# A change to a kernel

A Trainium2 kernel in Tile. Each change is traced through the code before it is run; then its result is given, and at the end why.

## The inputs

From the reference program:

~~~python
D_MODEL = 1024
BATCH = 1
SEQ = 512
DEPTH = 1
CTX_LEN = 256
GRID_W = 64
H_A = 8
DK_A = 128
DV_A = 128
W_A = H_A * DV_A
QKV_A = 2 * H_A * DK_A + W_A
CONV_W = 5
H_B = 4
DQK_B = 128
DV_B = 256
W_B = H_B * DV_B
CHUNK = 64
EPS = 1e-6
COL_NAMES = ('a_q', 'a_k', 'a_v', 'a_z', 'a_beta', 'a_alpha',
             'b_q', 'b_k', 'b_v', 'b_o', 'b_z', 'b_i', 'b_f',
             'g_a', 'g_b')
COL_SIZES = (H_A * DK_A, H_A * DK_A, W_A, W_A, 2 * H_A, 2 * H_A,
             H_B * DQK_B, H_B * DQK_B, W_B, W_B, W_B, 2 * H_B, 2 * H_B,
             D_MODEL, D_MODEL)
COL_OFFSETS = tuple(int(o) for o in np.cumsum(COL_SIZES)[:-1])
N_COLS = int(sum(COL_SIZES))
kernel_name = 'hybrid_deltanet_mlstm_prefix_dit'
_drawn_inputs = setup_inputs
def setup_inputs(seed: int = 0) -> dict:
    key = jax.random.key(seed)
    ks = jax.random.split(key, 20)
    f32 = jnp.float32
    def nrm(k, shape, s):
        return jax.random.normal(k, shape, f32) * s
    x = nrm(ks[0], (BATCH, SEQ, D_MODEL), 1.0)
    c = nrm(ks[1], (BATCH, D_MODEL), 1.0)
    ctx = nrm(ks[2], (BATCH, CTX_LEN, D_MODEL), 1.0)
    c_ctx = nrm(ks[3], (D_MODEL,), 1.0)
    ada_w = nrm(ks[4], (DEPTH, D_MODEL, 3 * D_MODEL), 0.5 * D_MODEL ** -0.5)
    ada_b = nrm(ks[5], (DEPTH, 3 * D_MODEL), 0.02)
    norm_g = 1.0 + nrm(ks[6], (DEPTH, D_MODEL), 0.02)
    w_in = nrm(ks[7], (DEPTH, D_MODEL, N_COLS), D_MODEL ** -0.5)
    conv_w = nrm(ks[8], (DEPTH, CONV_W, QKV_A), CONV_W ** -0.5)
    a_log = jnp.log(jax.random.uniform(ks[9], (DEPTH, 2, H_A), f32, 1.0, 16.0))
    dt = jnp.exp(jax.random.uniform(ks[10], (DEPTH, 2, H_A), f32,
                                    math.log(1e-3), math.log(1e-1)))
    dt_bias = dt + jnp.log(-jnp.expm1(-dt))
    norm_a_g = 1.0 + nrm(ks[11], (DEPTH, DV_A), 0.02)
    i_bias = nrm(ks[12], (DEPTH, 2, H_B), 0.1)
    f_bias = jnp.linspace(3.0, 6.0, H_B, dtype=f32) + nrm(ks[13], (DEPTH, 2, H_B), 0.1)
    norm_b_g = 1.0 + nrm(ks[14], (DEPTH, DV_B), 0.02)
    w_pa = nrm(ks[15], (DEPTH, W_A, D_MODEL), W_A ** -0.5)
    w_pb = nrm(ks[16], (DEPTH, W_B, D_MODEL), W_B ** -0.5)
    w_out = nrm(ks[17], (DEPTH, D_MODEL, D_MODEL), D_MODEL ** -0.5)
    final_g = 1.0 + nrm(ks[18], (D_MODEL,), 0.02)
    return {'x': x, 'c': c, 'ctx': ctx, 'c_ctx': c_ctx, 'ada_w': ada_w, 'ada_b': ada_b,
            'norm_g': norm_g, 'w_in': w_in, 'conv_w': conv_w, 'a_log': a_log,
            'dt_bias': dt_bias, 'norm_a_g': norm_a_g, 'i_bias': i_bias, 'f_bias': f_bias,
            'norm_b_g': norm_b_g, 'w_pa': w_pa, 'w_pb': w_pb, 'w_out': w_out,
            'final_g': final_g}
def setup_inputs(seed=0):
    import zlib
    import numpy as np
    out = dict(_drawn_inputs(seed))
    spreads = {}
    factors = {'c_ctx': 3.429,
     'ada_b': 4.939,
     'norm_g': 8.0,
     'a_log': 2.745,
     'norm_a_g': 25.98,
     'i_bias': 33.117,
     'norm_b_g': 41.47,
     'final_g': 8.394}
    for name, (base, spread) in spreads.items():
        noise = np.random.default_rng([zlib.crc32(name.encode()), seed]).standard_normal(out[name].shape)
        drawn = base * np.exp(spread * noise) if base else spread * noise
        out[name] = __import__('jax').numpy.asarray(drawn.astype(out[name].dtype))
    for name, factor in factors.items():
        out[name] = (out[name] * factor).astype(out[name].dtype)
    return out
~~~

## The kernel

This version passes the check below. Parts that the changes do not touch are left out, as marked.

~~~python
from contextlib import ExitStack
import concourse.bass as bass
import concourse.tile as tile
from concourse import mybir
from concourse.masks import make_identity
F32 = mybir.dt.float32
F32R = mybir.dt.float32r
AF = mybir.ActivationFunctionType
ALU = mybir.AluOpType
P = 128
D = 1024
KT = D // P
T = 512
TC = 256
TT = T + TC
NCH = TT // P
NCC = TC // P
NLC = T // P
GW = 64
GR = T // GW
HA = 8
HB = 4
DVB = 256
EPS = 1e-6
O_AQ, O_AK, O_AV, O_AZ, O_AB = 0, 1024, 2048, 3072, 4096
O_BQ, O_BK, O_BV, O_BO, O_BZ, O_BI = 4128, 4640, 5152, 6176, 7200, 8224
O_GA, O_GB = 8240, 9264
SEG = TC + 4
CW = TT + 4
def conv_col(ch):
    return ch * P if ch < NCC else SEG + (ch - NCC) * P
def hybrid(tc, x, c, ctx_in, c_ctx, ada_w, ada_b, norm_g, w_in, conv_w, a_log, dt_bias,
           norm_a_g, i_bias, f_bias, norm_b_g, w_pa, w_pb, w_out, final_g, out, dbg=None):
    nc = tc.nc
    es = ExitStack()
    const = es.enter_context(tc.tile_pool(name="const", bufs=1))
    hpool = es.enter_context(tc.tile_pool(name="hpool", bufs=1))
    wpool = es.enter_context(tc.tile_pool(name="wpool", bufs=2))
    dram = es.enter_context(tc.tile_pool(name="dram", bufs=1, space=bass.MemoryType.DRAM))
    ps_d = es.enter_context(tc.tile_pool(name="ps_d", bufs=3, space=bass.MemoryType.PSUM))
    ps_m = es.enter_context(tc.tile_pool(name="ps_m", bufs=4, space=bass.MemoryType.PSUM))
    ps_o = es.enter_context(tc.tile_pool(name="ps_o", bufs=1, space=bass.MemoryType.PSUM))
    def dump(name, t):
        if dbg and name in dbg:
            nc.sync.dma_start(dbg[name], t)
    def psd():
        return ps_d.tile([P, 512], F32, tag="d", name="psd")
    def psm():
        return ps_m.tile([P, 512], F32, tag="m", name="psm")
    def bc(ap, shape):
        return ap.broadcast_to(shape)
    def select(o, i, n, keep_ge):
        s = 1 if keep_ge else -1
        nc.gpsimd.affine_select(out=o, in_=i, pattern=[[0, n], [s, P]], compare_op=ALU.is_ge,
                                fill=0.0, base=0, channel_multiplier=-s)
    ident = const.tile([P, P], F32, name="ident")
    make_identity(nc, ident)
    ones = const.tile([P, P], F32, name="ones")
    nc.vector.memset(ones, 1.0)
    m_le = const.tile([P, P], F32, name="m_le")
    m_ge = const.tile([P, P], F32, name="m_ge")
    m_gt = const.tile([P, P], F32, name="m_gt")
    m_lt = const.tile([P, P], F32, name="m_lt")
    m_first = const.tile([P, P], F32, name="m_first")
    m_last = const.tile([P, P], F32, name="m_last")
    for m, st, base, cm, op in ((m_le, 1, 0, -1, ALU.is_ge), (m_ge, -1, 0, 1, ALU.is_ge),
                                (m_gt, -1, 0, 1, ALU.is_gt), (m_lt, 1, 0, -1, ALU.is_gt),
                                (m_first, 0, 0, 1, ALU.is_equal), (m_last, 0, 1 - P, 1, ALU.is_equal)):
        nc.gpsimd.affine_select(out=m, in_=ones, pattern=[[st, P]], compare_op=op, fill=0.0,
                                base=base, channel_multiplier=cm)
    neg1 = const.tile([P, P], F32, name="neg1")
    neg2 = const.tile([P, P], F32, name="neg2")
# ... lines 73 to 78 left out
    cpow = const.tile([P, 2], F32, name="cpow")
    nc.vector.memset(cpow[:, 0:1], -0.5)
    nc.vector.memset(cpow[:, 1:2], 0.5)
    hh = hpool.tile([P, KT, TT], F32R, name="hh")
    hl = hpool.tile([P, KT, TT], F32R, name="hl")
    xperm = x.rearrange("(r w) d -> w r d", w=GW)
    operm = out.rearrange("(r w) d -> w r d", w=GW)
    prm = const.tile([P, 51], F32, name="prm")
    cwt = const.tile([P, 120], F32, name="cwt")
    gbias = const.tile([P, 48], F32, name="gbias")
    alog = const.tile([P, 16], F32, name="alog")
    GS = const.tile([P, KT, 2], F32, name="GS")
    SH = const.tile([P, KT, 2], F32, name="SH")
    gate_row = const.tile([1, D], F32, name="gate_row")
    st = ExitStack()
    sp = st.enter_context(tc.tile_pool(name="start", bufs=1))
    prow = sp.tile([51, P], F32, name="prow")
    for r0, n, src in ((0, 24, ada_b[0].rearrange("(r p) -> r p", p=P)), (24, 8, norm_g[0].rearrange("(r p) -> r p", p=P)),
                       (32, 8, c[0].rearrange("(r p) -> r p", p=P)), (40, 8, c_ctx.rearrange("(r p) -> r p", p=P)),
                       (48, 1, norm_a_g), (49, 2, norm_b_g[0].rearrange("(r p) -> r p", p=P))):
        nc.sync.dma_start(prow[r0:r0 + n, :], src)
    xts = []
    xview = [xperm[16 * i:16 * i + 16] for i in range(NLC)] + [ctx_in[P * i:P * i + P, :] for i in range(NCC)]
    tok0 = [TC + P * i for i in range(NLC)] + [P * i for i in range(NCC)]
    for i in range(NCH):
        t = sp.tile([P, D], F32, name=f"xt{i}")
# ... lines 105 to 109 left out
    def load_ada(b):
        for k2 in range(4):
            t = wpool.tile([P, 2, 512], F32, tag="raw", name="ada_t", bufs=3)
            nc.sync.dma_start(t, adr[:, 2 * k2:2 * k2 + 2, b:b + 512])
            ada_t[b, k2] = t
    crow = sp.tile([120, P], F32, name="crow")
    nc.sync.dma_start(crow, conv_w[0].rearrange("k (r p) -> (k r) p", p=P))
    nc.vector.memset(gbias[:, 0:16], 0.0)
    for c0, n, src in ((16, 16, dt_bias), (32, 8, i_bias), (40, 8, f_bias)):
# ... lines 119 to 126 left out
    sc = sp.tile([P, KT, 2], F32, name="sc")
    nc.scalar.activation(sc, prm[:, 32:48].rearrange("p (s k) -> p k s", s=2), AF.Silu)
    norm_a = prm[:, 48:49]
    ss = sp.tile([P, NCH], F32, name="ss")
    rs = sp.tile([P, NCH], F32, name="rs")
    junk = sp.tile([P, D], F32, name="junk")
    xn = sp.tile([P, KT, TT], F32, name="xn")
    dg = []
    for i in range(NCH):
# ... lines 136 to 138 left out
        g = sp.tile([P, P], F32, name=f"dg{i}")
# ... lines 140 to 148 left out
    for bi, b in enumerate(ada_blocks):
        load_ada(b)
        pa = psd()
        for kt in range(KT):
            nc.tensor.matmul(pa[0:2, :], sc[:, kt, :], ada_t[b, kt // 2][:, kt % 2, :], start=kt == 0, stop=kt == KT - 1)
        row = sp.tile([2, 512], F32, tag="arow", name="arow", bufs=2)
# ... lines 155 to 166 left out
        else:
            g1 = sp.tile([P, 4, 2], F32, tag="g1", name="g1", bufs=2)
# ... lines 169 to 171 left out
            for kt in range(k0, k0 + 4):
                for s, t0, t1 in ((0, TC, TT), (1, 0, TC)):
                    xs = xn[:, kt, t0:t1]
                    nc.scalar.activation(hh[:, kt, t0:t1], xs, AF.Identity, bias=SH[:, kt, s:s + 1], scale=GS[:, kt, s:s + 1])
                    nc.vector.tensor_scalar(xs, xs, GS[:, kt, s:s + 1], SH[:, kt, s:s + 1], op0=ALU.mult, op1=ALU.add)
                    nc.vector.tensor_tensor(hl[:, kt, t0:t1], xs, hh[:, kt, t0:t1].bitcast(F32), op=ALU.subtract)
                dump(f"h{kt}", xn[:, kt, :])
    def load_w(src, c0, n=P):
        raw = wpool.tile([P, KT, n], F32, tag="raw", name="raw", bufs=3)
        nc.sync.dma_start(raw, src[:, c0:c0 + n].rearrange("(kt p) n -> p kt n", p=P))
        wh = wpool.tile([P, KT, n], F32R, tag="wh", name="wh")
        nc.scalar.copy(wh, raw)
        wl = wpool.tile([P, KT, n], F32R, tag="wl", name="wl")
        nc.vector.tensor_tensor(wl, raw, wh.bitcast(F32), op=ALU.subtract)
        return wh, wl
    win = w_in[0]
    def dense_ch(w, rh, rl, t0, t1):
        wh, wl = w
        ps = psd()
        o = ps[:, 0:t1 - t0]
        for kt in range(KT):
            nc.tensor.matmul(o, wh[:, kt, :], rh[:, kt, t0:t1], start=kt == 0, stop=False)
            nc.tensor.matmul(o, wh[:, kt, :], rl[:, kt, t0:t1], start=False, stop=False)
            nc.tensor.matmul(o, wl[:, kt, :], rh[:, kt, t0:t1], start=False, stop=kt == KT - 1)
        return o
    gcol = const.tile([P, NCH, 32], F32, name="gcol")
    EGC = const.tile([P, NCH, 16], F32, name="EGC")
    NEGC = const.tile([P, NCH, 16], F32, name="NEGC")
    EKD = const.tile([P, NCH, 16], F32, name="EKD")
    EGL = const.tile([P, NCH, 16], F32, name="EGL")
    KW = const.tile([P, NCH, 8], F32, name="KW")
    BB = const.tile([P, NCH, 8], F32, name="BB")
    EM = const.tile([P, NCH, 8], F32, name="EM")
    SCL = const.tile([P, NCH, 8], F32, name="SCL")
    rows_d = dram.tile([32, T], F32, name="rows_d")
    wg = sp.tile([P, KT, 48], F32, name="wg")
# ... lines 208 to 210 left out
    wg2 = sp.tile([P, KT, 96], F32R, name="wg2")
    nc.scalar.copy(wg2[:, :, 0:48], wg)
    nc.vector.tensor_tensor(wg2[:, :, 48:96], wg, wg2[:, :, 0:48].bitcast(F32), op=ALU.subtract)
    GT = sp.tile([P, NCH, 48], F32, name="GT")
    for half in range(2):
# ... lines 216 to 229 left out
    X = sp.tile([P, NCH, 24], F32, name="X")
    nc.vector.tensor_copy(X[:, :, 0:16], GT[:, :, 16:32])
    nc.vector.tensor_scalar(X[:, :, 16:24], GT[:, :, 40:48], -1.0, None, op0=ALU.mult)
    E = sp.tile([P, NCH, 24], F32, name="E")
    nc.vector.scalar_tensor_tensor(E, X, -1.0, X, op0=ALU.mult, op1=ALU.max)
    nc.scalar.activation(E, E, AF.Exp, scale=-1.0)
    S1 = sp.tile([P, NCH, 24], F32, name="S1")
    S2 = sp.tile([P, NCH, 24], F32, name="S2")
# ... lines 238 to 241 left out
    Q = sp.tile([P, NCH, 24], F32, name="Q")
# ... lines 243 to 247 left out
    SPX = sp.tile([P, NCH, 24], F32, name="SPX")
    nc.vector.scalar_tensor_tensor(SPX, Q, 2.0, X, op0=ALU.mult, op1=ALU.add)
    ea = sp.tile([P, 16], F32, name="ea")
    nc.scalar.activation(ea, alog, AF.Exp)
    nc.vector.tensor_scalar(ea, ea, -1.0, None, op0=ALU.mult)
    PKA = sp.tile([P, NCH, 96], F32, name="PKA")
    PKB = sp.tile([P, NCH, 96], F32, name="PKB")
    LF = sp.tile([P, NCH, 8], F32, name="LF")
# ... lines 256 to 264 left out
    RA = sp.tile([96, TT], F32, name="RA")
    RB = sp.tile([96, TT], F32, name="RB")
    MR = sp.tile([96, TT], F32, name="MR")
    nc.vector.memset(MR, 0.0)
    for pk, rr in ((PKA, RA), (PKB, RB)):
        for half in range(2):
# ... lines 271 to 281 left out
    MC = sp.tile([P, NCH, 8], F32, name="MC")
    for half in range(2):
# ... lines 284 to 287 left out
        sl = slice(3 * half, 3 * half + 3)
# ... lines 289 to 291 left out
    GG = sp.tile([P, 2, NCH, 8], F32, name="GG")
    L2 = sp.tile([P, 2, NCH, 4], F32, name="L2")
    M2 = sp.tile([P, 2, NCH, 4], F32, name="M2")
    for d in range(2):
        nc.vector.tensor_copy(GG[:, d], gcol[:, :, 8 * d:8 * d + 8])
        nc.vector.tensor_copy(L2[:, d], LF[:, :, 4 * d:4 * d + 4])
        nc.vector.tensor_copy(M2[:, d], MC[:, :, 4 * d:4 * d + 4])
    def v16(t):
        return t.rearrange("p c (d h) -> p d c h", d=2)
    def cums(masks, src, n):
        pt = psm()
        for d in range(2):
            nc.tensor.matmul(pt[:, n * d:n * d + n], masks[d], src[:, d].rearrange("p c h -> p (c h)"), start=d == 0, stop=d == 1)
        return pt[:, 0:2 * n].rearrange("p (d c h) -> p d c h", d=2, c=NCH)
# ... lines 306 to 313 left out
    mend = sp.tile([P, 2, NCH, 4], F32, name="mend")
    mprev = sp.tile([P, 2, NCH, 4], F32, name="mprev")
# ... lines 316 to 321 left out
    AA = sp.tile([P, 2, NCH, 4], F32, name="AA")
    INT = sp.tile([P, 2, NCH, 4], F32, name="INT")
    tmpk = sp.tile([P, 2, NCH, 4], F32, name="tmpk")
# ... lines 325 to 337 left out
    tmps = sp.tile([P, 2, NCH, 4], F32, name="tmps")
# ... lines 339 to 342 left out
    pk = sp.tile([P, NLC, 32], F32, name="pk")
# ... lines 344 to 350 left out
    rows = sp.tile([32, T], F32, name="rows")
# ... lines 352 to 356 left out
    ya_d = dram.tile([D, T], F32, name="ya_d")
    yb_d = dram.tile([D, T], F32, name="yb_d")
    ms = ExitStack()
    mx = ms.enter_context(tc.tile_pool(name="mx", bufs=1))
    def zeroed(name, shape):
        t = mx.tile(shape, F32, name=name)
        nc.gpsimd.memset(t, 0.0)
        return t
    NPAD = 2
    pads = [zeroed(f"pad{i}", [P, CW + 4]) for i in range(NPAD)]
    pad_n = [0]
    TCt = zeroed("TCt", [64, 32, 32])
    A1 = zeroed("A1", [P, NCH, P])
    B1 = zeroed("B1", [P, NCH, P])
    A2, B2 = A1, B1
    XFs = [[zeroed(f"XF{d}{i}", [P, NCH, P]) for d in range(2)] for i in range(1)]
    heads = {}
    def qkv(h):
        res = {}
        for ty, off in (("k", O_AK), ("v", O_AV), ("q", O_AQ)):
            w = load_w(win, off + P * h)
            pad = pads[pad_n[0] % NPAD]
            pad_n[0] += 1
            p0 = dense_ch(w, hh, hl, TC, TT)
            nc.scalar.copy(pad[:, SEG + 2:SEG + 2 + T].rearrange("p (r w) -> p r w", w=GW), p0.rearrange("p (w r) -> p r w", r=GR))
            if ty != "q":
                p1 = dense_ch(w, hh, hl, 0, TC)
                nc.scalar.copy(pad[:, 2:2 + TC], p1)
                a0, n = 0, CW
            else:
                a0, n = SEG, T
            ti = {"q": 0, "k": 8, "v": 16}[ty] + h
            acc = mx.tile([P, n], F32, tag="cv" + ty, name="cv" + ty, bufs=1 if ty == "v" else 2)
            nc.vector.tensor_scalar(acc, pad[:, a0:a0 + n], cwt[:, ti:ti + 1], None, op0=ALU.mult)
            for k in range(1, 5):
                nc.vector.scalar_tensor_tensor(acc, pad[:, a0 + k:a0 + k + n], cwt[:, 24 * k + ti:24 * k + ti + 1],
                                               acc, op0=ALU.mult, op1=ALU.add)
            nc.scalar.activation(acc, acc, AF.Silu)
            res[ty] = acc
            dump(f"{ty}{h}", acc)
        heads[h] = res
    def t2(name):
        return mx.tile([P, T], F32, tag="t2", name=name, bufs=5)
    def transposes(src, cols):
        pt = psm()
        for i, cl in enumerate(cols):
            nc.tensor.transpose(pt[:, P * i:P * i + P], src[:, cl:cl + P], ident)
        return pt
    LAT = [conv_col(ch) for ch in range(NCC, NCH)]
    CTXC = [conv_col(ch) for ch in range(NCC)]
    BATCH = ((0, 3), (3, 6))
    def dn_prep(h):
        r = heads[h]
        k, v, q = r["k"], r["v"], r["q"]
        KTm = mx.tile([P, NCH, P], F32, tag="KT", name="KTm", bufs=2)
        ssk = mx.tile([P, NCH], F32, tag="ssk", name="ssk", bufs=2)
        sjunk = mx.tile([P, P], F32, tag="junk", name="sjunk")
# ... lines 414 to 419 left out
        rk2 = mx.tile([P, NCH], F32, tag="rk2", name="rk2", bufs=2)
        nk = mx.tile([P, NCH], F32, tag="nk", name="nk", bufs=2)
# ... lines 422 to 424 left out
        C1 = mx.tile([P, 2, NCH], F32, tag="C1", name="C1", bufs=2)
        C1E = mx.tile([P, 2, NCH], F32, tag="C1E", name="C1E", bufs=2)
# ... lines 427 to 429 left out
        Vt = mx.tile([P, NCH, P], F32, tag="Vt", name="Vt", bufs=2)
        for b0, b1 in BATCH:
            pt = transposes(v, [conv_col(ch) for ch in range(b0, b1)])
            n = b1 - b0
            nc.vector.tensor_tensor(Vt[:, b0:b1, :], pt[:, 0:n * P].rearrange("p (c i) -> p c i", i=P),
                                    nk[:, b0:b1].unsqueeze(2).broadcast_to([P, n, P]), op=ALU.mult)
        Dm = mx.tile([P, NCH, P], F32, tag="Dm", name="Dm")
        GD = Dm
        PD = mx.tile([P, NLC, P], F32, tag="Pm1", name="PD")
        for b0, b1 in BATCH:
            n = b1 - b0
            mm = []
            for d in range(2):
                m = mx.tile([P, n, P], F32, tag="Mm", name="Mm", bufs=2)
# ... lines 444 to 460 left out
            for i, ch in enumerate(range(b0, b1)):
                cl = conv_col(ch)
                nc.tensor.matmul(pt[:, P * i:P * i + P], k[:, cl:cl + P], k[:, cl:cl + P], start=i == 0, stop=i == n - 1)
            nc.vector.tensor_tensor(GD[:, b0:b1, :].rearrange("p c i -> p (c i)"), pt[:, 0:n * P],
                                    Dm[:, b0:b1, :].rearrange("p c i -> p (c i)"), op=ALU.mult)
        for b in range(4):
            sl = slice(32 * b, 32 * b + 32)
            for d in range(2):
                nc.vector.tensor_tensor(TCt[32 * d:32 * d + 32, 6 * b:6 * b + 6, :], GD[sl, :, sl],
                                        C1[sl, d, :].unsqueeze(2).broadcast_to([32, NCH, 32]), op=ALU.mult)
        L = mx.tile([64, 32, 32], F32, tag="L", name="L")
        Y = mx.tile([64, 32, 32], F32, tag="Y", name="Y")
        nc.vector.transpose(L[0:32], TCt[0:32].rearrange("p l i -> p i l"))
        nc.vector.transpose(L[32:64].rearrange("p r c -> p c r"), TCt[32:64].rearrange("p l i -> p i l"))
        nc.gpsimd.memset(Y, 0.0)
        nc.gpsimd.memset(Y.rearrange("p a b -> p (a b)")[:, 0:1024:33], 1.0)
        tmp = mx.tile([64, 256], F32, tag="tmp", name="tmp")
        for s in range(31):
# ... lines 479 to 483 left out
        XN = mx.tile([64, 32, 32], F32, tag="L", name="XN")
        XV = TCt
        nc.vector.transpose(XN.rearrange("p l s -> p s l"), Y)
        nc.vector.transpose(XV.rearrange("p l s -> p s l"), Y.rearrange("p r c -> p c r"))
        Xf, Xb, XfT, XbT = XN[0:32], XV[32:64], XV[0:32], XN[32:64]
        def place(dst, src, b):
            sl = slice(32 * b, 32 * b + 32)
            nc.gpsimd.tensor_copy(dst[sl, :, sl], src[:, 6 * b:6 * b + 6, :])
        XF = XFs[0]
        for b in range(4):
            place(A1, XbT if b % 2 else XfT, b)
            place(B1, Xf if b % 2 else Xb, b)
        for i, j in ((1, 0), (2, 3)):
# ... lines 497 to 501 left out
        cm = mx.tile([P, 2, NCH], F32, tag="cm", name="cm", bufs=2)
# ... lines 503 to 510 left out
        W = mx.tile([P, NCH, P], F32, tag="W", name="W")
        def prods(lhs, rhs, b0, b1):
            pt = psm()
            for i, ch in enumerate(range(b0, b1)):
                nc.tensor.matmul(pt[:, P * i:P * i + P], lhs[:, ch, :], rhs[:, ch, :], start=i == 0, stop=ch == b1 - 1)
            return pt[:, 0:(b1 - b0) * P].rearrange("p (c i) -> p c i", i=P)
# ... lines 517 to 534 left out
        W2 = mx.tile([P, NCH, P], F32, tag="W", name="W2")
# ... lines 536 to 544 left out
        P0 = mx.tile([P, NLC, P], F32, tag="Pm0", name="P0")
        select(P0, PD, NLC, True)
        select(PD, PD, NLC, False)
        Pm, Qd = [P0, PD], []
        for d in range(2):
            eg = t2("eg")
            nc.sync.dma_start(eg, rows_d[8 * d + h].partition_broadcast(P))
            t = mx.tile([P, T], F32, tag=f"Qd{d}", name="Qd")
            nc.gpsimd.tensor_tensor(t, q, eg, op=ALU.mult)
            Qd.append(t)
        q2 = t2("q2")
        nc.gpsimd.tensor_tensor(q2, q, q, op=ALU.mult)
        pt = psm()
        for i in range(NLC):
            nc.tensor.matmul(pt[:, i:i + 1], q2[:, P * i:P * i + P], ones[:, 0:1], start=i == 0, stop=i == NLC - 1)
        ssq = mx.tile([P, NLC], F32, tag="ssq", name="ssq", bufs=2)
        nc.vector.tensor_scalar(ssq, pt[:, 0:NLC], EPS * P, EPS * EPS * P, op0=ALU.mult, op1=ALU.add)
        r.update(KT=KTm, Vt=Vt, C1=C1, C1E=C1E, XF=XF, Pm=Pm, Qd=Qd, ssq=ssq)
    ORDER = (list(range(NCH)), list(range(NCC))[::-1] + list(range(NCC, NCH))[::-1])
    def dn_scan(h):
        r = heads[h]
        k = r["k"]
        ops = ps_o.tile([P, 512], F32, tag="o", name="ops")
        S = [None, None]
        nmm = 0
        for s in range(NCH):
            for d in range(2):
                ch = ORDER[d][s]
                cl = conv_col(ch)
                g = 8 * d + h
                pt = psm()
                if s == 0:
                    R = r["Vt"][:, ch, :]
                else:
                    nc.tensor.matmul(pt[:, 0:P], k[:, cl:cl + P], S[d], start=True, stop=True)
                    R = mx.tile([P, P], F32, tag="R", name="R", bufs=3)
                    nc.vector.scalar_tensor_tensor(R, pt[:, 0:P], NEGC[:, ch, g:g + 1], r["Vt"][:, ch, :], op0=ALU.mult, op1=ALU.add)
                nc.tensor.matmul(pt[:, P:2 * P], r["XF"][d][:, ch, :], R, start=True, stop=True)
                if s < NCH - 1:
                    ud = mx.tile([P, P], F32, tag="ud", name="ud", bufs=3)
                    nc.scalar.activation(ud, pt[:, P:2 * P], AF.Copy, scale=r["C1E"][:, d, ch:ch + 1])
                if s >= NCC:
                    u = mx.tile([P, P], F32, tag="u", name="u", bufs=3)
                    nc.vector.tensor_scalar(u, pt[:, P:2 * P], r["C1"][:, d, ch:ch + 1], None, op0=ALU.mult)
                    cc = ch - NCC
                    o = ops[:, P * cc:P * cc + P]
                    nc.tensor.matmul(o, r["Qd"][d][:, P * cc:P * cc + P], S[d], start=nmm == 0, stop=False)
                    nmm += 2
                    nc.tensor.matmul(o, r["Pm"][d][:, cc, :], u, start=False, stop=nmm == 4 * NLC)
                if s < NCH - 1:
                    nc.tensor.matmul(pt[:, 2 * P:3 * P], r["KT"][:, ch, :], ud, start=True, stop=True)
                    Sn = mx.tile([P, P], F32, tag=f"S{d}", name="Sn", bufs=2)
                    if s == 0:
                        nc.scalar.copy(Sn, pt[:, 2 * P:3 * P])
                    else:
                        nc.vector.scalar_tensor_tensor(Sn, S[d], EGL[:, ch, g:g + 1], pt[:, 2 * P:3 * P], op0=ALU.mult, op1=ALU.add)
                    S[d] = Sn
        r["o"] = ops
    def dn_out(h):
        r = heads.pop(h)
        w = load_w(win, O_AZ + P * h)
        pz = dense_ch(w, hh, hl, TC, TT)
        sz = t2("sz")
        nc.scalar.activation(sz, pz, AF.Silu)
        ops = r["o"]
        so = mx.tile([P, NLC], F32, tag="so", name="so", bufs=2)
        on = t2("on").rearrange("p (c i) -> p c i", i=P)
        for i in range(NLC):
            nc.scalar.activation(on[:, i, :], ops[:, P * i:P * i + P], AF.Square, accum_out=so[:, i:i + 1])
        nc.vector.scalar_tensor_tensor(so, so, 1.0 / P, r["ssq"], op0=ALU.mult, op1=ALU.add)
        nc.gpsimd.tensor_tensor(so, so, cpow[:, 0:1].broadcast_to([P, NLC]), op=ALU.pow)
        nc.vector.tensor_tensor(on, ops.rearrange("p (c i) -> p c i", i=P), so.unsqueeze(2).broadcast_to([P, NLC, P]), op=ALU.mult)
        dump(f"on{h}", on)
        pt = psm()
        for i in range(NLC):
            nc.tensor.transpose(pt[:, P * i:P * i + P], on[:, i, :], ident)
        ya = t2("ya")
        nc.vector.scalar_tensor_tensor(ya.rearrange("p (w r) -> p w r", r=GR), pt.rearrange("p (r w) -> p w r", w=GW), norm_a,
                                       sz.rearrange("p (w r) -> p w r", r=GR), op0=ALU.mult, op1=ALU.mult)
        nc.sync.dma_start(ya_d[P * h:P * h + P, :], ya)
    ml = {}
    def ml_dense(j):
        w = load_w(win, O_BK + P * j)
        k = mx.tile([P, TT], F32, tag="mk", name="mk")
        sck = float(P) ** -0.5
        nc.scalar.activation(k[:, TC:TT], dense_ch(w, hh, hl, TC, TT), AF.Copy, scale=sck)
        nc.scalar.activation(k[:, 0:TC], dense_ch(w, hh, hl, 0, TC), AF.Copy, scale=sck)
        w = load_w(win, O_BQ + P * j)
        q = mx.tile([P, T], F32, tag="mq", name="mq")
        nc.scalar.copy(q, dense_ch(w, hh, hl, TC, TT))
        V = mx.tile([P, NCH, DVB + 4], F32, tag="mV", name="mV")
        nc.gpsimd.memset(V[:, :, DVB:DVB + 1], 1.0)
        for half in range(2):
            wh, wl = load_w(win, O_BV + DVB * j + P * half)
            for ch0 in (0, 3):
                ps = psd()
                n = 0
                for ch in range(ch0, ch0 + 3):
                    o = ps[:, P * (ch - ch0):P * (ch - ch0) + P]
                    tk = slice(P * ch, P * ch + P)
                    for kt in range(KT):
                        for a, b in ((hh, wh), (hh, wl), (hl, wh)):
                            nc.tensor.matmul(o, a[:, kt, tk], b[:, kt, :], start=n == 0, stop=n == 3 * 3 * KT - 1)
                            n += 1
                nc.scalar.copy(V[:, ch0:ch0 + 3, P * half:P * half + P], ps[:, 0:3 * P].rearrange("p (c i) -> p c i", i=P))
        ml[j] = (q, k, V)
    def ml_mix(j):
        q, k, V = ml[j]
        NV = DVB + 1
        kw = []
        for d in range(2):
            kw.append(mx.tile([P, NCH, P], F32, tag=f"kw{d}", name="kw"))
# ... lines 657 to 662 left out
        ps = psm()
# ... lines 664 to 666 left out
        for d in range(2):
# ... lines 668 to 674 left out
            t = mx.tile([P, T], F32, tag=f"wt{d}", name="wt")
# ... lines 676 to 679 left out
            t = mx.tile([P, T], F32, tag=f"Qs{d}", name="Qs")
            nc.gpsimd.tensor_tensor(t, q, ib, op=ALU.mult)
            Qs.append(t)
        H = mx.tile([P, NLC, DVB], F32, tag="H", name="H")
        C = [None, None]
        for s in range(NCH):
            for d in range(2):
                ch = ORDER[d][s]
                g = 4 * d + j
                if s >= NCC:
# ... lines 690 to 693 left out
                    den = mx.tile([P, 2], F32, tag="den", name="den", bufs=3)
# ... lines 695 to 698 left out
                    if s < NCC + NLC // 2:
                        nc.scalar.activation(H[:, cc, :], pn[:, 0:DVB], AF.Copy, scale=den[:, 1:2])
                    else:
                        nc.vector.scalar_tensor_tensor(H[:, cc, :], pn[:, 0:DVB], den[:, 1:2], H[:, cc, :], op0=ALU.mult, op1=ALU.add)
                if s < NCH - 1:
                    pc = psm()
                    nc.tensor.matmul(pc[:, 0:NV], kw[d][:, ch, :], V[:, ch, 0:NV], start=True, stop=True)
                    Cn = mx.tile([P, DVB + 4], F32, tag=f"C{d}", name="Cn", bufs=2)
                    if s == 0:
                        nc.scalar.copy(Cn[:, 0:NV], pc[:, 0:NV])
                    else:
                        nc.vector.scalar_tensor_tensor(Cn[:, 0:NV], C[d][:, 0:NV], SCL[:, ch, g:g + 1], pc[:, 0:NV], op0=ALU.mult, op1=ALU.add)
                    C[d] = Cn
        ml[j] = H
    def ml_out(j):
        H = ml.pop(j)
        dump(f"H{j}", H)
        sh = mx.tile([P, NLC], F32, tag="sh", name="sh", bufs=2)
        hj = mx.tile([P, DVB], F32, tag="junk", name="hj")
        for i in range(NLC):
            nc.scalar.activation(hj, H[:, i, :], AF.Square, accum_out=sh[:, i:i + 1])
        nc.vector.tensor_scalar(sh, sh, 1.0 / DVB, EPS, op0=ALU.mult, op1=ALU.add)
        nc.gpsimd.tensor_tensor(sh, sh, cpow[:, 0:1].broadcast_to([P, NLC]), op=ALU.pow)
        nc.vector.tensor_tensor(H, H, sh.unsqueeze(2).broadcast_to([P, NLC, DVB]), op=ALU.mult)
        for half in range(2):
            w = load_w(win, O_BO + DVB * j + P * half)
            og = t2("og")
            nc.scalar.activation(og, dense_ch(w, hh, hl, TC, TT), AF.Sigmoid)
            w = load_w(win, O_BZ + DVB * j + P * half)
            zz = t2("zz")
            nc.scalar.activation(zz, dense_ch(w, hh, hl, TC, TT), AF.Silu)
            nc.gpsimd.tensor_tensor(og, og, zz, op=ALU.mult)
            pt = psm()
            for i in range(NLC):
                nc.tensor.transpose(pt[:, P * i:P * i + P], H[:, i, P * half:P * half + P], ident)
            yb = t2("yb")
            nc.vector.scalar_tensor_tensor(yb, pt, prm[:, 49 + half:50 + half], og, op0=ALU.mult, op1=ALU.mult)
            r0 = DVB * j + P * half
            nc.sync.dma_start(yb_d[r0:r0 + P, :], yb)
    qkv(0)
    for h in range(HA):
        dn_prep(h)
        dn_scan(h)
        dn_out(h)
        if h % 2 == 0:
            ml_dense(h // 2)
        else:
            ml_mix(h // 2)
            ml_out(h // 2)
        if h + 1 < HA:
            qkv(h + 1)
    ms.close()
    my = es.enter_context(tc.tile_pool(name="my", bufs=1))
    yh = my.tile([P, KT, T], F32R, name="yh")
    yl = my.tile([P, KT, T], F32R, name="yl")
    mgs = ExitStack()
    mg = mgs.enter_context(tc.tile_pool(name="mg", bufs=1))
    parts = []
    for name, src in (("a", ya_d), ("b", yb_d)):
        ph = mg.tile([P, KT, T], F32R, name=f"y{name}h")
        pl = mg.tile([P, KT, T], F32R, name=f"y{name}l")
        for kt in range(KT):
            t = mg.tile([P, T], F32, tag="yld", name="yld", bufs=2)
            nc.sync.dma_start(t, src[P * kt:P * kt + P, :])
            nc.scalar.copy(ph[:, kt, :], t)
            nc.vector.tensor_tensor(pl[:, kt, :], t, ph[:, kt, :].bitcast(F32), op=ALU.subtract)
        parts.append((ph, pl))
    for n in range(KT):
        terms = []
        for (ph, pl), wsrc, goff in ((parts[0], w_pa[0], O_GA), (parts[1], w_pb[0], O_GB)):
            w = load_w(win, goff + P * n)
            g = mg.tile([P, T], F32, tag="sg", name="sg", bufs=2)
            nc.scalar.activation(g, dense_ch(w, hh, hl, TC, TT), AF.Sigmoid)
            w = load_w(wsrc, P * n)
            t = mg.tile([P, T], F32, tag="yt", name="yt", bufs=2)
            nc.vector.tensor_tensor(t, dense_ch(w, ph, pl, 0, T), g, op=ALU.mult)
            terms.append(t)
        nc.gpsimd.tensor_tensor(terms[0], terms[0], terms[1], op=ALU.add)
        nc.scalar.copy(yh[:, n, :], terms[0])
        nc.vector.tensor_tensor(yl[:, n, :], terms[0], yh[:, n, :].bitcast(F32), op=ALU.subtract)
    mgs.close()
    mg = es.enter_context(tc.tile_pool(name="mo", bufs=1))
    gbc = mg.tile([P, D], F32, name="gbc")
    fbc = mg.tile([P, D], F32, name="fbc")
    abr = mg.tile([1, D], F32, name="abr")
    nc.sync.dma_start(abr, ada_b[:, 2 * D:3 * D])
    nc.vector.tensor_tensor(abr, abr, gate_row, op=ALU.add)
    g_d = dram.tile([1, D], F32, name="g_d")
    nc.sync.dma_start(g_d, abr)
    nc.sync.dma_start(gbc, g_d[0].partition_broadcast(P))
    nc.sync.dma_start(fbc, final_g.partition_broadcast(P))
    xr = [mg.tile([P, D], F32, tag="xr", name="xr", bufs=4) for i in range(NLC)]
    for i in range(NLC):
        nc.sync.dma_start(xr[i], xview[i])
    sf = mg.tile([P, NLC], F32, name="sf")
    NO = 8
    for n in range(NO):
        wh, wl = load_w(w_out[0], P * n)
        ps = psd()
        m = 0
        for i in range(NLC):
            for kt in range(KT):
                for a, b in ((yh, wh), (yh, wl), (yl, wh)):
                    nc.tensor.matmul(ps[:, P * i:P * i + P], a[:, kt, P * i:P * i + P], b[:, kt, :], start=m == 0, stop=m == NLC * KT * 3 - 1)
                    m += 1
        for i in range(NLC):
            cs = slice(P * n, P * n + P)
            t = mg.tile([P, P], F32, tag="ot", name="ot", bufs=3)
            nc.vector.tensor_tensor(t, ps[:, P * i:P * i + P], gbc[:, cs], op=ALU.mult)
            nc.vector.tensor_tensor(xr[i][:, cs], xr[i][:, cs], t, op=ALU.add)
    for i in range(NLC):
        oj = mg.tile([P, D], F32, tag="oj", name="oj", bufs=2)
        nc.scalar.activation(oj, xr[i], AF.Square, accum_out=sf[:, i:i + 1])
        nc.vector.tensor_scalar(sf[:, i:i + 1], sf[:, i:i + 1], 1.0 / D, EPS, op0=ALU.mult, op1=ALU.add)
        nc.gpsimd.tensor_tensor(sf[:, i:i + 1], sf[:, i:i + 1], cpow[:, 0:1], op=ALU.pow)
        nc.vector.scalar_tensor_tensor(oj, xr[i], sf[:, i:i + 1], fbc, op0=ALU.mult, op1=ALU.mult)
        nc.sync.dma_start(operm[16 * i:16 * i + 16], oj)
    es.close()
_INS = ['x', 'c', 'ctx', 'c_ctx', 'ada_w', 'ada_b', 'norm_g', 'w_in', 'conv_w', 'a_log', 'dt_bias',
        'norm_a_g', 'i_bias', 'f_bias', 'norm_b_g', 'w_pa', 'w_pb', 'w_out', 'final_g']
def kernel(**inputs):
# ... lines 820 to 824 left out
    for name in _INS:
        a = np.ascontiguousarray(inputs[name])
        arrays[f"in_{name}"] = a
        ap = nc.dram_tensor(f"in_{name}", a.shape, mybir.dt.from_np(a.dtype), kind="ExternalInput").ap()
        aps.append(ap[0] if name in ('x', 'ctx') else ap)
    o = nc.dram_tensor("out_0", (T, D), F32, kind="ExternalOutput").ap()
# ... lines 831 to 835 left out
~~~

## The check

Each version is built for the chip and then run in the instruction-level simulator with its race detector on. The run must end, and the outputs must be finite and agree with the reference within bounds. A version can fail by a data race, a semaphore race, a deadlock, NaN or inf, wrong values, a read of memory that it has not written, or a refusal by the build. The simulator fills memory that was never written with NaN and refuses most reads of bytes that still belong to an earlier tile. Tile gives a tile its slot at its first write; tiles of one tag take their slots in the order in which the code first writes them, while other ready work may be reordered; a deadlock over slots is found when the kernel is built.

## Change 1, to the kernel above

~~~diff
--- before.py
+++ after.py
@@ -34,12 +34,13 @@
     nc = tc.nc
     es = ExitStack()
     const = es.enter_context(tc.tile_pool(name="const", bufs=1))
-    hpool = es.enter_context(tc.tile_pool(name="hpool", bufs=1))
     wpool = es.enter_context(tc.tile_pool(name="wpool", bufs=2))
     dram = es.enter_context(tc.tile_pool(name="dram", bufs=1, space=bass.MemoryType.DRAM))
     ps_d = es.enter_context(tc.tile_pool(name="ps_d", bufs=3, space=bass.MemoryType.PSUM))
     ps_m = es.enter_context(tc.tile_pool(name="ps_m", bufs=4, space=bass.MemoryType.PSUM))
     ps_o = es.enter_context(tc.tile_pool(name="ps_o", bufs=1, space=bass.MemoryType.PSUM))
+    hs = ExitStack()
+    hpool = hs.enter_context(tc.tile_pool(name="hpool", bufs=1))
     def dump(name, t):
         if dbg and name in dbg:
             nc.sync.dma_start(dbg[name], t)
@@ -53,20 +54,24 @@
         s = 1 if keep_ge else -1
         nc.gpsimd.affine_select(out=o, in_=i, pattern=[[0, n], [s, P]], compare_op=ALU.is_ge,
                                 fill=0.0, base=0, channel_multiplier=-s)
+    hh = hpool.tile([P, KT, TT], F32R, name="hh")
+    hl = hpool.tile([P, KT, TT], F32R, name="hl")
     ident = const.tile([P, P], F32, name="ident")
     make_identity(nc, ident)
     ones = const.tile([P, P], F32, name="ones")
     nc.vector.memset(ones, 1.0)
-    m_le = const.tile([P, P], F32, name="m_le")
-    m_ge = const.tile([P, P], F32, name="m_ge")
+    st = ExitStack()
+    sp = st.enter_context(tc.tile_pool(name="start", bufs=1))
+    m_le = sp.tile([P, P], F32, name="m_le")
+    m_ge = sp.tile([P, P], F32, name="m_ge")
     m_gt = const.tile([P, P], F32, name="m_gt")
     m_lt = const.tile([P, P], F32, name="m_lt")
-    m_first = const.tile([P, P], F32, name="m_first")
-    m_last = const.tile([P, P], F32, name="m_last")
-    for m, st, base, cm, op in ((m_le, 1, 0, -1, ALU.is_ge), (m_ge, -1, 0, 1, ALU.is_ge),
+    m_first = sp.tile([P, P], F32, name="m_first")
+    m_last = sp.tile([P, P], F32, name="m_last")
+    for m, inc, base, cm, op in ((m_le, 1, 0, -1, ALU.is_ge), (m_ge, -1, 0, 1, ALU.is_ge),
                                 (m_gt, -1, 0, 1, ALU.is_gt), (m_lt, 1, 0, -1, ALU.is_gt),
                                 (m_first, 0, 0, 1, ALU.is_equal), (m_last, 0, 1 - P, 1, ALU.is_equal)):
-        nc.gpsimd.affine_select(out=m, in_=ones, pattern=[[st, P]], compare_op=op, fill=0.0,
+        nc.gpsimd.affine_select(out=m, in_=ones, pattern=[[inc, P]], compare_op=op, fill=0.0,
                                 base=base, channel_multiplier=cm)
     neg1 = const.tile([P, P], F32, name="neg1")
     neg2 = const.tile([P, P], F32, name="neg2")
@@ -79,8 +84,6 @@
     cpow = const.tile([P, 2], F32, name="cpow")
     nc.vector.memset(cpow[:, 0:1], -0.5)
     nc.vector.memset(cpow[:, 1:2], 0.5)
-    hh = hpool.tile([P, KT, TT], F32R, name="hh")
-    hl = hpool.tile([P, KT, TT], F32R, name="hl")
     xperm = x.rearrange("(r w) d -> w r d", w=GW)
     operm = out.rearrange("(r w) d -> w r d", w=GW)
     prm = const.tile([P, 51], F32, name="prm")
@@ -90,8 +93,6 @@
     GS = const.tile([P, KT, 2], F32, name="GS")
     SH = const.tile([P, KT, 2], F32, name="SH")
     gate_row = const.tile([1, D], F32, name="gate_row")
-    st = ExitStack()
-    sp = st.enter_context(tc.tile_pool(name="start", bufs=1))
     prow = sp.tile([51, P], F32, name="prow")
     for r0, n, src in ((0, 24, ada_b[0].rearrange("(r p) -> r p", p=P)), (24, 8, norm_g[0].rearrange("(r p) -> r p", p=P)),
                        (32, 8, c[0].rearrange("(r p) -> r p", p=P)), (40, 8, c_ctx.rearrange("(r p) -> r p", p=P)),
@@ -176,14 +177,19 @@
                     nc.vector.tensor_scalar(xs, xs, GS[:, kt, s:s + 1], SH[:, kt, s:s + 1], op0=ALU.mult, op1=ALU.add)
                     nc.vector.tensor_tensor(hl[:, kt, t0:t1], xs, hh[:, kt, t0:t1].bitcast(F32), op=ALU.subtract)
                 dump(f"h{kt}", xn[:, kt, :])
-    def load_w(src, c0, n=P):
-        raw = wpool.tile([P, KT, n], F32, tag="raw", name="raw", bufs=3)
-        nc.sync.dma_start(raw, src[:, c0:c0 + n].rearrange("(kt p) n -> p kt n", p=P))
-        wh = wpool.tile([P, KT, n], F32R, tag="wh", name="wh")
+    whs = wpool.tile([P, 2, KT, P], F32R, name="whs", bufs=1)
+    wls = wpool.tile([P, 2, KT, P], F32R, name="wls", bufs=1)
+    slot = [0]
+    def split_w(src, c0, wh, wl):
+        raw = wpool.tile([P, KT, P], F32, tag="raw", name="raw", bufs=3)
+        nc.sync.dma_start(raw, src[:, c0:c0 + P].rearrange("(kt p) n -> p kt n", p=P))
         nc.scalar.copy(wh, raw)
-        wl = wpool.tile([P, KT, n], F32R, tag="wl", name="wl")
         nc.vector.tensor_tensor(wl, raw, wh.bitcast(F32), op=ALU.subtract)
-        return wh, wl
+    def load_w(src, c0, at=None):
+        i = slot[0] % 2 if at is None else at
+        slot[0] = i + 1
+        split_w(src, c0, whs[:, i], wls[:, i])
+        return whs[:, i], wls[:, i]
     win = w_in[0]
     def dense_ch(w, rh, rl, t0, t1):
         wh, wl = w
@@ -365,7 +371,8 @@
     NPAD = 2
     pads = [zeroed(f"pad{i}", [P, CW + 4]) for i in range(NPAD)]
     pad_n = [0]
-    TCt = zeroed("TCt", [64, 32, 32])
+    TL = zeroed("TL", [P, 32, 32])
+    TCt, L = TL[64:128], TL[0:64]
     A1 = zeroed("A1", [P, NCH, P])
     B1 = zeroed("B1", [P, NCH, P])
     A2, B2 = A1, B1
@@ -386,7 +393,7 @@
             else:
                 a0, n = SEG, T
             ti = {"q": 0, "k": 8, "v": 16}[ty] + h
-            acc = mx.tile([P, n], F32, tag="cv" + ty, name="cv" + ty, bufs=1 if ty == "v" else 2)
+            acc = mx.tile([P, n], F32, tag="cv" + ty, name="cv" + ty, bufs=2 if ty == "v" else 3)
             nc.vector.tensor_scalar(acc, pad[:, a0:a0 + n], cwt[:, ti:ti + 1], None, op0=ALU.mult)
             for k in range(1, 5):
                 nc.vector.scalar_tensor_tensor(acc, pad[:, a0 + k:a0 + k + n], cwt[:, 24 * k + ti:24 * k + ti + 1],
@@ -405,7 +412,7 @@
     LAT = [conv_col(ch) for ch in range(NCC, NCH)]
     CTXC = [conv_col(ch) for ch in range(NCC)]
     BATCH = ((0, 3), (3, 6))
-    def dn_prep(h):
+    def dn_prepa(h):
         r = heads[h]
         k, v, q = r["k"], r["v"], r["q"]
         KTm = mx.tile([P, NCH, P], F32, tag="KT", name="KTm", bufs=2)
@@ -433,9 +440,9 @@
             n = b1 - b0
             nc.vector.tensor_tensor(Vt[:, b0:b1, :], pt[:, 0:n * P].rearrange("p (c i) -> p c i", i=P),
                                     nk[:, b0:b1].unsqueeze(2).broadcast_to([P, n, P]), op=ALU.mult)
-        Dm = mx.tile([P, NCH, P], F32, tag="Dm", name="Dm")
+        Dm = mx.tile([P, NCH, P], F32, tag="Dm", name="Dm", bufs=2)
         GD = Dm
-        PD = mx.tile([P, NLC, P], F32, tag="Pm1", name="PD")
+        PD = mx.tile([P, NLC, P], F32, tag="Pm1", name="PD", bufs=2)
         for b0, b1 in BATCH:
             n = b1 - b0
             mm = []
@@ -466,12 +473,11 @@
         for b in range(4):
             sl = slice(32 * b, 32 * b + 32)
             for d in range(2):
-                nc.vector.tensor_tensor(TCt[32 * d:32 * d + 32, 6 * b:6 * b + 6, :], GD[sl, :, sl],
+                nc.vector.tensor_tensor(TL[64 + 32 * d:96 + 32 * d, 6 * b:6 * b + 6, :], GD[sl, :, sl],
                                         C1[sl, d, :].unsqueeze(2).broadcast_to([32, NCH, 32]), op=ALU.mult)
-        L = mx.tile([64, 32, 32], F32, tag="L", name="L")
         Y = mx.tile([64, 32, 32], F32, tag="Y", name="Y")
-        nc.vector.transpose(L[0:32], TCt[0:32].rearrange("p l i -> p i l"))
-        nc.vector.transpose(L[32:64].rearrange("p r c -> p c r"), TCt[32:64].rearrange("p l i -> p i l"))
+        nc.vector.transpose(L[0:32], TL[64:96].rearrange("p l i -> p i l"))
+        nc.vector.transpose(L[32:64].rearrange("p r c -> p c r"), TL[96:128].rearrange("p l i -> p i l"))
         nc.gpsimd.memset(Y, 0.0)
         nc.gpsimd.memset(Y.rearrange("p a b -> p (a b)")[:, 0:1024:33], 1.0)
         tmp = mx.tile([64, 256], F32, tag="tmp", name="tmp")
@@ -481,11 +487,14 @@
             nc.vector.tensor_tensor(tv, L[:, s + 1:32, s:s + 1].broadcast_to([64, m, w]),
                                     Y[:, s:s + 1, 0:w].broadcast_to([64, m, w]), op=ALU.mult)
             nc.vector.tensor_tensor(Y[:, s + 1:32, 0:w], Y[:, s + 1:32, 0:w], tv, op=ALU.subtract)
-        XN = mx.tile([64, 32, 32], F32, tag="L", name="XN")
-        XV = TCt
+        XN, XV = L, TCt
         nc.vector.transpose(XN.rearrange("p l s -> p s l"), Y)
         nc.vector.transpose(XV.rearrange("p l s -> p s l"), Y.rearrange("p r c -> p c r"))
-        Xf, Xb, XfT, XbT = XN[0:32], XV[32:64], XV[0:32], XN[32:64]
+        r.update(k=k, q=q, KT=KTm, Vt=Vt, C1=C1, C1E=C1E, GD=GD, PD=PD)
+    def dn_prepb(h):
+        r = heads[h]
+        k, q, C1, GD, PD = r["k"], r["q"], r["C1"], r["GD"], r["PD"]
+        Xf, Xb, XfT, XbT = TL[0:32], TL[96:128], TL[64:96], TL[32:64]
         def place(dst, src, b):
             sl = slice(32 * b, 32 * b + 32)
             nc.gpsimd.tensor_copy(dst[sl, :, sl], src[:, 6 * b:6 * b + 6, :])
@@ -559,7 +568,7 @@
             nc.tensor.matmul(pt[:, i:i + 1], q2[:, P * i:P * i + P], ones[:, 0:1], start=i == 0, stop=i == NLC - 1)
         ssq = mx.tile([P, NLC], F32, tag="ssq", name="ssq", bufs=2)
         nc.vector.tensor_scalar(ssq, pt[:, 0:NLC], EPS * P, EPS * EPS * P, op0=ALU.mult, op1=ALU.add)
-        r.update(KT=KTm, Vt=Vt, C1=C1, C1E=C1E, XF=XF, Pm=Pm, Qd=Qd, ssq=ssq)
+        r.update(XF=XF, Pm=Pm, Qd=Qd, ssq=ssq)
     ORDER = (list(range(NCH)), list(range(NCC))[::-1] + list(range(NCC, NCH))[::-1])
     def dn_scan(h):
         r = heads[h]
@@ -600,12 +609,15 @@
                         nc.vector.scalar_tensor_tensor(Sn, S[d], EGL[:, ch, g:g + 1], pt[:, 2 * P:3 * P], op0=ALU.mult, op1=ALU.add)
                     S[d] = Sn
         r["o"] = ops
-    def dn_out(h):
-        r = heads.pop(h)
+    def z_dense(h):
         w = load_w(win, O_AZ + P * h)
         pz = dense_ch(w, hh, hl, TC, TT)
         sz = t2("sz")
         nc.scalar.activation(sz, pz, AF.Silu)
+        heads[h]["sz"] = sz
+    def dn_out(h):
+        r = heads.pop(h)
+        sz = r["sz"]
         ops = r["o"]
         so = mx.tile([P, NLC], F32, tag="so", name="so", bufs=2)
         on = t2("on").rearrange("p (c i) -> p c i", i=P)
@@ -635,18 +647,18 @@
         V = mx.tile([P, NCH, DVB + 4], F32, tag="mV", name="mV")
         nc.gpsimd.memset(V[:, :, DVB:DVB + 1], 1.0)
         for half in range(2):
-            wh, wl = load_w(win, O_BV + DVB * j + P * half)
-            for ch0 in (0, 3):
-                ps = psd()
-                n = 0
-                for ch in range(ch0, ch0 + 3):
-                    o = ps[:, P * (ch - ch0):P * (ch - ch0) + P]
-                    tk = slice(P * ch, P * ch + P)
-                    for kt in range(KT):
-                        for a, b in ((hh, wh), (hh, wl), (hl, wh)):
-                            nc.tensor.matmul(o, a[:, kt, tk], b[:, kt, :], start=n == 0, stop=n == 3 * 3 * KT - 1)
-                            n += 1
-                nc.scalar.copy(V[:, ch0:ch0 + 3, P * half:P * half + P], ps[:, 0:3 * P].rearrange("p (c i) -> p c i", i=P))
+            load_w(win, O_BV + DVB * j + P * half, at=half)
+        for ch0 in range(0, NCH, 2):
+            ps = psd()
+            n = 0
+            for ch in range(ch0, ch0 + 2):
+                o = ps[:, DVB * (ch - ch0):DVB * (ch - ch0) + DVB]
+                tk = slice(P * ch, P * ch + P)
+                for kt in range(KT):
+                    for a, b in ((hh, whs), (hh, wls), (hl, whs)):
+                        nc.tensor.matmul(o, a[:, kt, tk], b[:, :, kt, :], start=n == 0, stop=n == 2 * 3 * KT - 1)
+                        n += 1
+            nc.scalar.copy(V[:, ch0:ch0 + 2, 0:DVB], ps.rearrange("p (c i) -> p c i", i=DVB))
         ml[j] = (q, k, V)
     def ml_mix(j):
         q, k, V = ml[j]
@@ -735,22 +747,45 @@
             nc.vector.scalar_tensor_tensor(yb, pt, prm[:, 49 + half:50 + half], og, op0=ALU.mult, op1=ALU.mult)
             r0 = DVB * j + P * half
             nc.sync.dma_start(yb_d[r0:r0 + P, :], yb)
+    sg_d = dram.tile([2 * KT, P, T], F32, name="sg_d")
+    def g_dense(n):
+        w = load_w(win, O_GA + P * n)
+        t = t2("sg")
+        nc.scalar.activation(t, dense_ch(w, hh, hl, TC, TT), AF.Sigmoid)
+        nc.sync.dma_start(sg_d[n], t)
+    gn = [0]
+    def g_some(n):
+        for _ in range(n):
+            if gn[0] < 2 * KT:
+                g_dense(gn[0])
+                gn[0] += 1
     qkv(0)
+    qkv(1)
+    dn_prepa(0)
     for h in range(HA):
-        dn_prep(h)
+        z_dense(h)
+        dn_prepb(h)
         dn_scan(h)
+        if h + 1 < HA:
+            dn_prepa(h + 1)
         dn_out(h)
+        if h + 2 < HA:
+            qkv(h + 2)
+        else:
+            g_some(4)
         if h % 2 == 0:
             ml_dense(h // 2)
         else:
             ml_mix(h // 2)
             ml_out(h // 2)
-        if h + 1 < HA:
-            qkv(h + 1)
+    g_some(2 * KT)
     ms.close()
+    hs.close()
     my = es.enter_context(tc.tile_pool(name="my", bufs=1))
     yh = my.tile([P, KT, T], F32R, name="yh")
     yl = my.tile([P, KT, T], F32R, name="yl")
+    HD = D // 2
+    wo = [(my.tile([P, KT, HD], F32R, name="woh"), my.tile([P, KT, HD], F32R, name="wol"))]
     mgs = ExitStack()
     mg = mgs.enter_context(tc.tile_pool(name="mg", bufs=1))
     parts = []
@@ -758,17 +793,16 @@
         ph = mg.tile([P, KT, T], F32R, name=f"y{name}h")
         pl = mg.tile([P, KT, T], F32R, name=f"y{name}l")
         for kt in range(KT):
-            t = mg.tile([P, T], F32, tag="yld", name="yld", bufs=2)
+            t = mg.tile([P, T], F32, tag="yld", name="yld", bufs=3)
             nc.sync.dma_start(t, src[P * kt:P * kt + P, :])
             nc.scalar.copy(ph[:, kt, :], t)
             nc.vector.tensor_tensor(pl[:, kt, :], t, ph[:, kt, :].bitcast(F32), op=ALU.subtract)
         parts.append((ph, pl))
     for n in range(KT):
         terms = []
-        for (ph, pl), wsrc, goff in ((parts[0], w_pa[0], O_GA), (parts[1], w_pb[0], O_GB)):
-            w = load_w(win, goff + P * n)
+        for i, ((ph, pl), wsrc) in enumerate(((parts[0], w_pa[0]), (parts[1], w_pb[0]))):
             g = mg.tile([P, T], F32, tag="sg", name="sg", bufs=2)
-            nc.scalar.activation(g, dense_ch(w, hh, hl, TC, TT), AF.Sigmoid)
+            nc.sync.dma_start(g, sg_d[KT * i + n])
             w = load_w(wsrc, P * n)
             t = mg.tile([P, T], F32, tag="yt", name="yt", bufs=2)
             nc.vector.tensor_tensor(t, dense_ch(w, ph, pl, 0, T), g, op=ALU.mult)
@@ -776,6 +810,11 @@
         nc.gpsimd.tensor_tensor(terms[0], terms[0], terms[1], op=ALU.add)
         nc.scalar.copy(yh[:, n, :], terms[0])
         nc.vector.tensor_tensor(yl[:, n, :], terms[0], yh[:, n, :].bitcast(F32), op=ALU.subtract)
+    def load_wo(half):
+        for n in range(HD // P):
+            cs = slice(P * n, P * n + P)
+            split_w(w_out[0], HD * half + P * n, wo[half][0][:, :, cs], wo[half][1][:, :, cs])
+    load_wo(0)
     mgs.close()
     mg = es.enter_context(tc.tile_pool(name="mo", bufs=1))
     gbc = mg.tile([P, D], F32, name="gbc")
@@ -791,20 +830,20 @@
     for i in range(NLC):
         nc.sync.dma_start(xr[i], xview[i])
     sf = mg.tile([P, NLC], F32, name="sf")
-    NO = 8
-    for n in range(NO):
-        wh, wl = load_w(w_out[0], P * n)
-        ps = psd()
-        m = 0
+    wo.append((mg.tile([P, KT, HD], F32R, name="woh1"), mg.tile([P, KT, HD], F32R, name="wol1")))
+    load_wo(1)
+    for half in range(2):
+        wh, wl = wo[half]
+        cs = slice(HD * half, HD * half + HD)
         for i in range(NLC):
+            ps = psd()
+            m = 0
             for kt in range(KT):
                 for a, b in ((yh, wh), (yh, wl), (yl, wh)):
-                    nc.tensor.matmul(ps[:, P * i:P * i + P], a[:, kt, P * i:P * i + P], b[:, kt, :], start=m == 0, stop=m == NLC * KT * 3 - 1)
+                    nc.tensor.matmul(ps, a[:, kt, P * i:P * i + P], b[:, kt, :], start=m == 0, stop=m == KT * 3 - 1)
                     m += 1
-        for i in range(NLC):
-            cs = slice(P * n, P * n + P)
-            t = mg.tile([P, P], F32, tag="ot", name="ot", bufs=3)
-            nc.vector.tensor_tensor(t, ps[:, P * i:P * i + P], gbc[:, cs], op=ALU.mult)
+            t = mg.tile([P, HD], F32, tag="ot", name="ot", bufs=2)
+            nc.vector.tensor_tensor(t, ps, gbc[:, cs], op=ALU.mult)
             nc.vector.tensor_tensor(xr[i][:, cs], xr[i][:, cs], t, op=ALU.add)
     for i in range(NLC):
         oj = mg.tile([P, D], F32, tag="oj", name="oj", bufs=2)
~~~

### Trace

1. The hunks in order.
- `hpool` moves to its own stack `hs`, opened after the PSUM pools.
- `m_le`, `m_ge`, `m_first`, `m_last` go from `const` to `sp`, which opens earlier; the loop name `st` becomes `inc`.
- `load_w` writes halves of the persistent `whs`/`wls` through `split_w`; tags `wh`/`wl` go.
- `TL` [128,32,32] holds both `L` (0:64) and `TCt` (64:128).
- `cvk`, `cvv`, `cvq`, `Dm`, `Pm1` each get one more buffer.
- `dn_prep` splits into `dn_prepa` and `dn_prepb`; `z_dense` leaves `dn_out`.
- `ml_dense` makes V with 256 columns per matmul.
- `g_dense` stores gates in DRAM `sg_d`; the head loop is reordered.
- `hs.close()` precedes `my`; `wo` holds `w_out` in two halves, and the output matmuls take 512 columns.

2. Does `st` survive? The old loop overwrote `st` before `st = ExitStack()`. The printed loop now binds `inc`, so the stack stays bound. Lines 73 to 78 are left out. `sp` opens after `hpool` and closes before `mx`. Then `ms.close()`, `hs.close()` follow, which is last in, first out.

3. Is a moved mask read after `sp` closes? `cums(masks, ...)` runs in the start phase. The printed `dn_prep` code uses `select`. Parts of `dn_prep` and `ml_mix` are left out, so a later use of `m_le` there cannot be excluded, and no printed line has one.

4. Space while `mx` is open, in bytes per partition.
- `const`: 3072 of square tiles, 4096 for `gate_row`, the rest 4192: 11360.
- `wpool`: raw 12288, `whs`+`wls` 16384: 28672. `hpool`: 49152.
- `mx`: pads 6208, TL 4096, A1/B1 6144, XF 6144, cvk 9264, cvv 6176, cvq 6144, t2 10240, KT 6144, junk 1024, Vt 6144, Dm 6144, Pm1 4096, Mm 3072, Y 4096, tmp 1024, W 3072, Pm0 2048, Qd 4096, R/ud/u 4608, S 2048, mk 3072, mq 2048, mV 6240, kw 6144, wt 4096, Qs 4096, H 4096, C about 4224, small tiles about 900: about 136900.
- Sum about 226100, against 229376 for 224 KiB.

The Trainium skill's SBUF page gives about 208 KiB after descriptor scratch, yet the passing version by the same count has 226100 - 7200, or 218900, already above 212992. So that reserve is evidently not taken in full here. The printed sum leaves 3.2 KiB below the active size; the exact limit stays a residual risk.

5. Do the weight halves collide? `i = slot[0] % 2`, then `slot[0] = i + 1`: trips give 0, 1, 0. In `ml_dense`, k takes one half, q the other, then `at=0` and `at=1` write both. Each write follows in program order the matmuls on the old contents, and Tile orders write after read on the tile's access history. After `at=1`, slot is 2, so the next load takes half 0. Every returned pair is used before two further loads; `dense_ch` follows directly. Closed.

6. V. `b[:, :, kt, :]` is [128,2,128], 256 moving columns, and `o` is [128,256]. The element counts agree, and the moving operand steps only along the partition in later dims. For `ch0`=0: ch 0 takes columns 0:256, ch 1 takes 256:512, one 2 KiB bank. `start` only at n=0 clears the bank's bits; the first write of ch 1 finds them clear and overwrites, as the Trainium skill's PSUM page states. Stop at n=47, being 2·3·8-1. Trips are 0, 2, 4, so six chunks. Column `half*128+c` matches the old placement. The ones column 256 is kept, since the copy covers 0:256.

7. TL. `TL[64 + 32*d:96 + 32*d]` gives 64:96 and 96:128. Its inputs `GD[sl]` and `C1[sl]` share a quadrant. Transposes go 64:96 to 0:32 and 96:128 to 32:64, whole 32-row blocks. The solve reads `L` (start 0) with `Y` (start 0): same quadrant, so the Vector page's two-input hang condition does not arise. Afterwards `XN=L` is 0:64 and `XV` is 64:128. Old Xf=XN[0:32] is TL[0:32]; Xb=XV[32:64] is TL[96:128]; XfT is TL[64:96]; XbT is TL[32:64]. All four match. Lanes 24 to 31 start as zeros from `zeroed`, solve to the identity, and remain harmless later: only entries off the diagonal are read by the solve.

8. Lifetimes in the new order. At h=0: qkv(0), qkv(1), prepa(0), z, prepb(0), scan(0), prepa(1), out(0), qkv(2). prepa(1) overwrites TL after prepb(0) placed it. XF(0) is rewritten by prepb(1), after scan(0). GD(0) is last needed in prepb(0), PD(0) in scan(0); two buffers suffice. k(0) ends at scan(0), so k(2) has a slot among three; v(2) follows prepa(1). At h=6 and 7 there is no qkv, and prepa(8) is skipped. `ssq` of h is used in out(h) before prepb(h+1). `ops` has one slot, read by out(h) before scan(h+1). Names needed in prepb in the printed lines are rebuilt from `r`; its left-out lines may need others.

9. Can tag `t2` lock up? `sz` now stays from z_dense to `ya`. Between them come eg, eg, q2, on, then `ya`, which reads `sz`: six tiles on five slots. The eg slots free after the Qd products, q2 after its matmuls, none waiting on `sz`. Slots come from a free pool, so `ya` takes one of those. Unseen prepa uses would also end within prepa. Closed on the printed lines.

10. Gates. `g_some(4)` at h=6, 7 makes 0 to 7; `g_some(2*KT)` makes 8 to 15 before `ms.close()`. Column for n=8 is 8240+1024=9264=O_GB. Reader takes `sg_d[KT * i + n]`, the same index, through tracked DRAM tile writes. `hh` is last read there, before `hs.close()`.

11. Output. `load_wo(0)` fills `my` tiles at columns 0:512, `load_wo(1)` fills `mo` tiles from column 512. Each `ps` gets 24 matmuls over a full bank, start at m=0, stop at 23. `gbc[:, cs]` is 512 wide, as is `t`. Space: about 40000 + 65536 + 79900 in `mg`, then 73700 in `mo`; ample.

12. Nothing in the printed lines leads to a failure. The riskiest new access is the solve and placement through `TL`, closed by `Xf, Xb, XfT, XbT = TL[0:32], TL[96:128], TL[64:96], TL[32:64]`, which matches the old views. Residual doubts, in order, are the space limit, an unseen use of a moved mask or name, and `sz` held in `t2`. The forecast is that the version passes.

Verdict before the run: it passes the check (chance of passing: 82 in 100).

### Result

The version deadlocked.

~~~text
DeadlockException: Deadlock detected!
Tile mV_3749 (needed by I-3750, InstMemset from kernel.py::648) is waiting for a slot of tag 'mV' (without tag= or offset=, a tile's tag is its name) of pool 'mx' (bufs=1); all of that tag's slots are held by mV_1944.
Tile Mm_3385 (needed by I-3386, InstTensorScalarAffineSelect from kernel.py::55) is waiting for a slot of tag 'Mm' (without tag= or offset=, a tile's tag is its name) of pool 'mx' (bufs=2); all of that tag's slots are held by Mm_3369, Mm_3371.
Tile Cn_2789 (needed by I-2790, InstTensorScalarPtr from kernel.py::722) is waiting for a slot of tag 'C1' of pool 'mx' (bufs=2); all of that tag's slots are held by C1_2416, Cn_2781.
Tile psd_3502 (needed by I-3503, InstMatmult from kernel.py::199) is waiting for a slot of tag 'd' of pool 'ps_d' (bufs=3); all of that tag's slots are held by psd_2972, psd_3003, psd_3042.
Tile raw_3751 (needed by I-3752, InstDMACopy from kernel.py::185) is waiting for a slot of tag 'raw' (without tag= or offset=, a tile's tag is its name) of pool 'wpool' (bufs=3); all of that tag's slots are held by raw_3624, raw_3661, raw_3718.
Tile Y_4282 (needed by I-4285, InstMemset from kernel.py::481) is waiting for a slot of tag 'Y' (without tag= or offset=, a tile's tag is its name) of pool 'mx' (bufs=1); all of that tag's slots are held by Y_3411.
If the tiles on a line above must be live at the same time, raise bufs= for their tag or give some of them another tag.
  line 870, in kernel: with tile.TileContext(nc) as tc:
~~~

## Trying a fix

The third line names the fault: `Cn_2789` waits for tag `C1`, whose two slots `C1_2416` and `Cn_2781` hold. `ml_mix` writes `tag=f"C{d}"`, which at d=1 is the tag of the `C1` tile in `dn_prepa`. The new order runs `dn_prepa(2)` before `ml_mix(0)`, at h=1, and the next trip's `dn_prepb(2)` and `dn_scan(2)` still read that `C1`. One slot remains, but each state update from s=1 reads the old `Cn` while writing a new one. Before, `dn_scan(h)` had ended `C1` by then. The waits on `mV`, `d`, `raw`, `Mm` and `Y` are likely consequences. The repair can give the states two slots of their own. A distinct tag does so exactly; a third large `C1` buffer would cost more space.

~~~diff
--- before.py
+++ after.py
@@ -716,5 +716,5 @@
                     pc = psm()
                     nc.tensor.matmul(pc[:, 0:NV], kw[d][:, ch, :], V[:, ch, 0:NV], start=True, stop=True)
-                    Cn = mx.tile([P, DVB + 4], F32, tag=f"C{d}", name="Cn", bufs=2)
+                    Cn = mx.tile([P, DVB + 4], F32, tag=f"Cst{d}", name="Cn", bufs=2)
                     if s == 0:
                         nc.scalar.copy(Cn[:, 0:NV], pc[:, 0:NV])
~~~

With `Cst0` and `Cst1`, the old and the new state have both slots, and the live `C1` of the next head blocks nothing. The remaining `C1` tag holds 48 bytes of data per tile, so two small slots are added against the counted 3.2 KiB of room. The other shared tag, `junk`, serves only short uses. A second lockup in `t2` through left-out lines of `dn_prepa`, or wrong values hidden by the deadlock, remain possible but less likely than a pass. Chance of passing: 86 in 100.

The patched version passed the check.

The pass confirms that separate slots for `Cn` remove the deadlock and hide no second one; the patched version was not run on a chip. The patch cures the fault, adds no order and gives up only the two small added slots. "The third line" is the third wait listed. "The other shared tag, `junk`" is false: `W` and `W2` share `tag="W"`, and `t2` serves many names. The print shows `dn_prepb` only unpacking `C1`, so its reading `C1` guesses at left-out lines; `dn_scan` reads it in print.

## Why change 1 failed

The deciding rule is that tiles of one pool whose tags come out as the same string share that tag's `bufs` slots, whatever their shapes and names, and a slot comes free only after its tile's last use. It rests on the code and the message. Before the change, each head's `C1` ended in `dn_scan(h)`, ahead of `ml_mix`, and the next `dn_prep` came after it, so the shared string was harmless.

On a chip. The build stops while the instructions are being ordered, so no program exists and nothing reaches a chip.

The trace in hindsight. Step 8 went wrong. Its order, "prepa(1), out(0), qkv(2)", stops before the `ml_dense` and `ml_mix` calls, and its lifetimes leave out `C1`, which `dn_prepa` now creates a head early. Step 9 asked about a lock-up for tag `t2` alone. Step 4 summed "C about 4224" without expanding `tag=f"C{d}"` at d=1.

The printed lines sufficed: the two tags with `bufs=2`, the read of `C[d]` in the instruction that writes `Cn`, and the head loop with `dn_prepa(h + 1)` before `ml_mix(h // 2)`, while the `dn_scan` that reads that `C1` is called only on the next trip. That scan cannot run ahead to free the slot, since it and `ml_mix` both take `psm()` tiles, which are first written in code order. Step 12's "Nothing in the printed lines leads to a failure" is therefore false, and its ranking of residual doubts omits the real one. Its space doubt did not come true: the patched version passed with two small slots more.

To carry over. When a change moves a tile's creation ahead of another routine in the same pool, expand every formatted tag to its literal strings. Then count, per string, the tiles live together across that routine against `bufs`.
